# A change to a kernel

A Trainium2 kernel in raw Bass. Each change is traced through the code before it is run; then its result is given, and at the end why.

## The inputs

From the reference program:

~~~python
D_MODEL = 1024
BATCH = 1
SEQ = 256
DEPTH = 2
N_MIXERS = 2
N_GDN_LAYERS = (DEPTH + 1) // 2
N_SB_LAYERS = DEPTH // 2
GDN_HEAD_DIM = 128
GDN_QK_HEADS = D_MODEL // 128
GDN_V_HEADS = 2 * GDN_QK_HEADS
GDN_KEY_DIM = GDN_QK_HEADS * GDN_HEAD_DIM
GDN_VAL_DIM = GDN_V_HEADS * GDN_HEAD_DIM
GDN_CONV_K = 4
GDN_CONV_DIM = 2 * GDN_KEY_DIM + GDN_VAL_DIM
GDN_IN_DIM = GDN_CONV_DIM + GDN_VAL_DIM + 2 * GDN_V_HEADS
GDN_CHUNK = 64
SB_HEAD_DIM = 128
SB_HEADS = D_MODEL // SB_HEAD_DIM
SB_DIM = SB_HEADS * SB_HEAD_DIM
SB_BLOCK = 128
FF_DIM = 7 * D_MODEL // 2
N_EXPERTS = 8
TOP_K = 2
DEEPNORM_ALPHA = (2.0 * DEPTH) ** 0.25
DEEPNORM_BETA = (8.0 * DEPTH) ** -0.25
LN_EPS = 1e-5
RMS_EPS = 1e-6
kernel_name = 'hybrid_gdn_stickbreak_moe_deepnorm'
~~~

The reference program's inputs, by name, type and shape:

~~~text
x: float32 [1, 256, 1024]
gdn_w_in: float32 [1, 1024, 6176]
gdn_conv_w: float32 [1, 4, 4096]
gdn_a_log: float32 [1, 16]
gdn_dt_bias: float32 [1, 16]
gdn_norm_w: float32 [1, 128]
gdn_w_out: float32 [1, 2048, 1024]
sb_w_in: float32 [1, 1024, 3072]
sb_w_out: float32 [1, 1024, 1024]
ffn_w_gate: float32 [1, 1024, 3584]
ffn_w_up: float32 [1, 1024, 3584]
ffn_w_down: float32 [1, 3584, 1024]
moe_router: float32 [1, 1024, 8]
moe_w_gate: float32 [1, 8, 1024, 3584]
moe_w_up: float32 [1, 8, 1024, 3584]
moe_w_down: float32 [1, 8, 3584, 1024]
ln_g: float32 [2, 2, 1024]
ln_b: float32 [2, 2, 1024]
~~~

## The kernel

This version passes the check below. Parts that the changes do not touch are left out, as marked.

~~~python
from contextlib import ExitStack
import concourse.bass as bass
from concourse import mybir
ALU = mybir.AluOpType
ACT = mybir.ActivationFunctionType
AX_X = mybir.AxisListType.X
F32 = mybir.dt.float32
F32R = mybir.dt.float32r
I32 = mybir.dt.int32
ds = bass.ds
P = 128
SEQ = 256
NT = SEQ // P
D = 1024
KD = D // P
# ... lines 16 to 24 left out
FF = 3584
FC = FF // 512
NE = 8
TOPK = 2
SBH = 8
MAX_OVER = 3
ROUNDS = NE + MAX_OVER + 1
# ... lines 32 to 44 left out
SBIN_UNITS = 12
SBOUT_UNITS = 4
U_OUT = A_UNITS
U_FFN = U_OUT + OUT_UNITS
U_SBIN = U_FFN + FFN_UNITS
U_SBOUT = U_SBIN + SBIN_UNITS
U_MOE = U_SBOUT + SBOUT_UNITS
# ... lines 52 to 64 left out
class Stages:
    def __init__(self, sem, names, lead=False):
        self.sem = sem
        self.names = list(names)
        self.lead = len(self.names) if lead else 0
        assert len(set(self.names)) == len(self.names)
    def after(self, name, turn=0):
        return turn * len(self.names) + self.names.index(name) + 1 + self.lead
def hybrid_trunk(nc, x, gdn_w_in, gdn_conv_w, gdn_a_log, gdn_dt_bias, gdn_norm_w, gdn_w_out,
                 sb_w_in, sb_w_out, ffn_w_gate, ffn_w_up, ffn_w_down,
                 moe_router, moe_w_gate, moe_w_up, moe_w_down, ln_g, ln_b, out):
    with ExitStack() as ctx:
        def sb(name, shape, dt=F32, where=ctx):
            return where.enter_context(nc.sbuf_tensor(name, shape, dt))
        def sem(name):
            return ctx.enter_context(nc.semaphore(name))
# ... lines 81 to 83 left out
        X = sb("X", [P, NT, D])
        cst = sb("cst", [P, 7, P])
        IDENT, LE, GT, LT, NGE, ONES, NONES = (cst[:, i, :] for i in range(7))
        iota = sb("iota", [P, P])
        tokid = sb("tokid", [P, NT])
        zeros = sb("zeros", [P, 256], F32R)
        rw = sb("rw", [P, KD, NE])
        rwh = sb("rwh", [P, KD, NE], F32R)
        rwl = sb("rwl", [P, KD, NE], F32R)
# ... lines 93 to 97 left out
        ps = ctx.enter_context(nc.psum_tensor("ps", [P, 8, 512], F32))
# ... lines 99 to 106 left out
        pa = ExitStack()
# ... lines 108 to 142 left out
        xTh = sb("xTh", [P, KD, SEQ], F32R, xs)
        xTl = sb("xTl", [P, KD, SEQ], F32R, xs)
# ... lines 145 to 147 left out
        xeh = sb("xeh", [P, KD, P], F32R, late)
        xel = sb("xel", [P, KD, P], F32R, late)
# ... lines 150 to 163 left out
        fm = ExitStack()
        w_hi_more = sb("w_hi_more", [P, DEEP - SPLIT, UNIT], F32R, fm)
        w_lo_more = sb("w_lo_more", [P, DEEP - SPLIT, UNIT], F32R, fm)
        rows_in = sb("rows_in", [P, D], F32, fm)
# ... lines 168 to 172 left out
        rt = {n: sb("rt_" + n, [P, NT, NE], F32, fm) for n in
# ... lines 174 to 176 left out
        rs = {n: sb("rs_" + n, [P, NT, 1], F32, fm) for n in
              ("m1", "i1", "m2", "i2", "df", "ex", "sm")}
        ov = sb("ov", [P, NE], F32, fm)
        ovp = sb("ovp", [P, NE], F32, fm)
        base = sb("base", [P, NE], F32, fm)
        over_at = sb("over_at", [P, NE], F32, fm)
        before = sb("before", [P, NE, NE], F32, fm)
        ovb = sb("ovb", [P, NE, NE], F32, fm)
        ind = sb("ind", [P, MAX_OVER, NE], F32, fm)
        slots = sb("slots", [P, TOPK, NT], F32, fm)
        sloti = sb("sloti", [P, TOPK * NT], I32, fm)
# ... lines 188 to 193 stand in the diff
        by_slot = nc.dram_tensor("by_slot", (ROUNDS * P, D), F32, kind="Internal").ap()
        meta_by_slot = nc.dram_tensor("meta_by_slot", (ROUNDS * P, 2), F32, kind="Internal").ap()
        raw_in = [sem(f"raw_in{i}") for i in range(RAW)]
        hi_done = sem("hi_done")
# ... lines 198 to 201 left out
        zeroed, sent, meta_sent, meta_in, rows_sem = (sem(n) for n in ("zeroed", "sent", "meta_sent", "meta_in", "rows_sem"))
# ... lines 203 to 208 left out
        xt_pe, xt_hi, xt_lo = sem("xt_pe"), sem("xt_hi"), sem("xt_lo")
        gdn_in = [sem(f"gdn_in{i}") for i in range(GRAW)]
        x_back = sem("x_back")
        S_pe = Stages(sem("S_pe"), ["cw", "baT", "ba", "gl"])
        S_act = Stages(sem("S_act"), ["bah", "eb", "ax", "ex", "ea", "ln", "eg", "kd", "sk"])
        S_dve = Stages(sem("S_dve"), ["bal", "cw", "baT", "ba", "xdt", "b1", "sp", "g", "neg", "kdc"])
# ... lines 215 to 233 left out
        ln_dve = [Stages(sem(f"ln_dve{k}"), [n for n in ("r0", "sa0", "sb0", "ag0", "r1", "rc0", "g0", "b0",
                                                         "sa1", "sb1", "ag1", "rc1", "g1", "b1")])
                  for k in range(4)]
        ln_act = [Stages(sem(f"ln_act{k}"), ["sd0", "sd1"]) for k in range(4)]
        y_done = sem("y_done")
        names = ("t", "s", "hh", "h", "hl")
        dense = {n: sem("dense_" + n) for n in names}
        moe = {n: sem("moe_" + n) for n in names}
        v_copied, q_copied, k_copied = sem("v_copied"), sem("q_copied"), sem("k_copied")
        score_done, abs_done, decay_done, log_done, plus_done, plus_cut = (
# ... lines 244 to 254 stand in the diff
        K_dve = Stages(sem("K_dve"), ["l0", "l1"])
        back_done, yh_done, yl_done, scattered = sem("back_done"), sem("yh_done"), sem("yl_done"), sem("scattered")
        def cols(w, half, c0):
            return w[half * 512:(half + 1) * 512, ds(c0, 512)].rearrange("(k p) n -> p k n", p=P)
# ... lines 259 to 266 left out
        def units(j, turn=0):
            return j + 6 * turn + 1 + CREDIT
# ... lines 269 to 276 left out
        def _(sp):
            def load(j, turn, src, k):
                sp.wait_ge(lo_done, units(j - (RAW if j >= U_FFN else GRAW), turn))
                sp.dma_start(raw_slot(j).rearrange("p (k n) -> p k n", k=k), src).then_inc(raw_sem(j), 16)
            for t in range(NT):
                sp.dma_start(X[:, t], x[0, t * P:(t + 1) * P, :]).then_inc(x_in[t], 16)
# ... lines 283 to 285 left out
            for c, (kind, i) in enumerate(CHUNKS):
# ... lines 287 to 289 left out
                if c == 6:
                    sp.wait_ge(cst_step, CST)
                    for b in range(ROUNDS):
                        sp.dma_start(by_slot[b * P:(b + 1) * P, :].rearrange("p (a n) -> p a n", n=256),
                                     zeros[:].bitcast(F32).unsqueeze(1).broadcast_to([P, 4, 256])).then_inc(zeroed, 16)
# ... lines 295 to 298 left out
            sp.wait_ge(w_done, 1)
            sp.wait_ge(diag_done, 4)
            sp.wait_ge(sqo_done, 2 * NG)
            for t in range(NT):
                sp.dma_start(X[:, t], x[0, t * P:(t + 1) * P, :]).then_inc(x_back, 16)
            sp.wait_ge(AV_done, NG)
            def chunk(base, turn, wg, wu, wd, c):
                for i, w in enumerate((wg, wu)):
                    for half in range(2):
                        load(base + 4 + 2 * i + half, turn + c, cols(w, half, (c + 1) * 512), 4)
                for half in range(2):
                    load(base + 8 + half, turn + c, rows(wd, c * 512 + half * 256), 2)
# ... lines 311 to 333 left out
            def slot_rows(r):
                sp.wait_ge(K_pe.sem, K_pe.after("x1", r - 1))
                sp.dma_start(rows_in[:], by_slot[ds(r * P, P), :]).then_inc(rows_sem, 16)
            def expert(r, e):
                wg, wu, wd = weights(e)
                first_chunk(U_MOE, FC * r, wg, wu)
                with sp.Fori(0, FC - 1) as c:
                    chunk(U_MOE, FC * r, wg, wu, wd, c)
                slot_rows(r + 1)
# ... lines 343 to 356 stand in the diff
            sp.wait_ge(R_dve.sem, R_dve.after("ni"))
            n = sp.value_load(idi[0:1, 0:1], min_val=NE, max_val=NE + MAX_OVER)
            with sp.If(n > NE):
                with sp.Fori(NE, n) as r:
                    e = sp.value_load(idi[0:1, ds(r - (NE - 1), 1)], min_val=0, max_val=NE - 1)
                    expert(r, e)
            for j in (U_MOE, U_MOE + 1):
                sp.wait_ge(lo_done, units(j - RAW, FC * n))
                sp.dma_start(raw_slot(j)[:, 0:NE], moe_router[0, 0:P, :]).then_inc(raw_sem(j), 16)
            for t in range(NT):
                sp.wait_ge(ln_dve[3].sem, ln_dve[3].after(f"b{t}"))
                sp.dma_start(out[0, t * P:(t + 1) * P, :], X[:, t]).then_inc(out_done, 16)
            sp.wait_ge(out_done, 16 * NT)
        @block.gpsimd
        def _(pool):
# ... lines 372 to 399 left out
            for t, half in PASSES:
                for gr in (2 * half, 2 * half + 1):
                    nc.gpsimd.tensor_tensor(et[:, group(t, gr), :], LE.unsqueeze(1).broadcast_to([P, HPG, P]),
                                            g[:, t, HPG * gr:HPG * gr + HPG].unsqueeze(2).broadcast_to([P, HPG, P]),
                                            ALU.mult).then_inc(seg_done, 1)
            for p, (t, half) in enumerate(PASSES):
                for s, gr in enumerate((2 * half, 2 * half + 1)):
# ... lines 407 to 413 left out
                    nc.gpsimd.tensor_tensor(e, e, cc[:, t, HPG * gr:HPG * gr + HPG].unsqueeze(2).broadcast_to([P, HPG, P]),
                                            ALU.mult).then_inc(mask_done, 1)
            pool.wait_ge(packed, 4)
            for j in range(SUB - 1):
# ... lines 418 to 427 left out
                nc.gpsimd.tensor_tensor(rest, rest, tmp, ALU.subtract).then_inc(sub_step, 1)
# ... lines 429 to 444 left out
            pool.wait_ge(R_dve.sem, R_dve.after("si"))
# ... lines 446 to 450 left out
            pool.wait_ge(R_dve.sem, R_dve.after("p2"))
# ... lines 452 to 459 left out
        def _(act):
# ... lines 461 to 470 left out
            def hi(j, turn=0):
                act.wait_ge(raw_sem(j), raw_count(j, turn))
                if j < U_MOE + SPLIT and isinstance(turn, int) and turn == 0:
                    act.wait_ge(unit_used, units(j - SPLIT))
                elif j < U_MOE + DEEP and isinstance(turn, int) and turn == 0:
                    act.wait_ge(mixed, SBH // 2)
                else:
                    act.wait_ge(unit_used, units(j - (DEEP if j >= U_MOE else SPLIT), turn))
                nc.scalar.activation(unit_hi(j), raw_slot(j), ACT.Copy).then_inc(hi_done, 1)
            def transposed(k, t, th, banks):
                for half in range(2):
                    act.wait_ge(xt_pe, 4 * k + 2 * t + half + 1)
# ... lines 483 to 494 stand in the diff
                act.dma_start(lnrow[:, 1, :], ln_b[k // 2, k % 2].partition_broadcast(P)).then_inc(ln_in, 16)
            for t in range(NT):
                transposed(0, t, xT0h, (4, 6))
            def first_tap(n):
# ... lines 499 to 503 left out
                act.wait_ge(unit_used, units(2 * c + 1))
# ... lines 505 to 523 left out
            def gate(i):
                c = ZS[i]
                act.wait_ge(unit_used, units(2 * c + 1))
# ... lines 527 to 557 left out
            nc.scalar.activation(onepeb[:], ba[:, :, 0:VH], ACT.Exp, scale=-1.0).then_inc(S_act.sem, 1)
# ... lines 559 to 561 left out
            nc.scalar.activation(axdt[:], axdt[:], ACT.Exp, scale=-1.0).then_inc(S_act.sem, 1)
            nc.scalar.activation(negA[:], negA[:], ACT.Exp).then_inc(S_act.sem, 1)
            act.wait_ge(S_act.sem, S_act.after("ex"))
# ... lines 565 to 576 left out
            nc.scalar.activation(eg1[:], ps[:, 7, 0:VH], ACT.Exp).then_inc(S_act.sem, 1)
            nc.scalar.activation(kdec[:], ps[:, 7, VH:2 * VH], ACT.Exp).then_inc(S_act.sem, 1)
# ... lines 579 to 588 left out
            nc.scalar.activation(rwh[:], rw[:], ACT.Copy).then_inc(R_act.sem, 1)
# ... lines 590 to 726 left out
            def silu(S, n, gate, hs, banks):
                act.wait_ge(unit_used, gate)
                act.wait_ge(S["t"], n + 1)
                nc.scalar.activation(hs[:], ps[:, banks, :], ACT.Silu).then_inc(S["s"], 1)
            def hidden(S, n, hTh, banks):
                act.wait_ge(S["t"], n + 2)
                nc.scalar.activation(hTh[:].rearrange("p t m d -> p t (m d)"), ps[:, banks, :], ACT.Copy).then_inc(S["hh"], 1)
# ... lines 734 to 759 left out
            def values(i):
                act.wait_ge(unit_used, units(U_SBIN + (11 if i else 1)))
                bank = 0 if i else 4
                nc.scalar.activation(vs[:, :, 512 * i:512 * i + 512], ps[:, bank:bank + 2, :], ACT.Copy).then_inc(v_copied, 1)
            def queries(i):
                act.wait_ge(unit_used, units(U_SBIN + (7 if i else 3)))
# ... lines 766 to 768 left out
            def exponential(p):
# ... lines 770 to 772 left out
                nc.scalar.activation(pair(spl, p), pair(spl, p), ACT.Exp, scale=-1.0).then_inc(decay_done, 1)
# ... lines 774 to 776 left out
            def weights(p):
                act.wait_ge(capped, p + 1)
                nc.scalar.activation(pair(spl, p), pair(spl, p), ACT.Exp).then_inc(prob_done, 1)
# ... lines 780 to 810 left out
            weights(2)
            weights(3)
            hi(U_SBIN + 15)
            mixed_high(2)
# ... lines 815 to 827 stand in the diff
                    nc.scalar.activation(xeh[:, 4 * half:4 * half + 4, :].rearrange("p k s -> p (k s)"), ps[:, half, :],
                                         ACT.Copy).then_inc(K_act.sem, 1)
            def output_hi(r):
                act.wait_ge(scattered, r + 1)
                act.wait_ge(unit_used, units(U_MOE + 5, FC * r + FC - 1))
                nc.scalar.activation(Yh[:], ps[:, 2:4, :].rearrange("p b n -> p (b n)"), ACT.Copy,
                                     scale=meta[:, ds(r, 1), 0:1].rearrange("p a b -> p (a b)")).then_inc(yh_done, 1)
            def chunk(n, gate, turn, before_silu=None, ahead=False):
                if not ahead:
                    hi(U_MOE + 2, turn)
                    hi(U_MOE + 3, turn)
                if before_silu:
                    before_silu()
                if not ahead:
                    hi(U_MOE + 4, turn)
                silu(moe, n, gate, hs1, slice(0, 1))
                for k in range(6 if ahead else 5, 8):
                    hi(U_MOE + k, turn)
                hidden(moe, n, hTh1, slice(1, 2))
            def round_(r, before_silu=None, ahead=False):
                chunk(FC * r, units(U_MOE + 1, FC * r), FC * r, before_silu, ahead)
                with act.Fori(1, FC) as c:
# ... lines 850 to 855 stand in the diff
            n = act.value_load(idi[0:1, 0:1], min_val=NE, max_val=NE + MAX_OVER)
            with act.Fori(1, n) as r:
                round_(r, lambda: output_hi(r - 1))
            output_hi(n - 1)
            layer_norm(3)
        @block.tensor
        def _(pe):
# ... lines 863 to 866 left out
            def split3(o, lh, ll, rh, rl, start, stop):
                nc.tensor.matmul(o, lh, rh, start=start, stop=False, skip_group_check=True)
                nc.tensor.matmul(o, lh, rl, start=False, stop=False, skip_group_check=True)
                return nc.tensor.matmul(o, ll, rh, start=False, stop=stop, skip_group_check=True)
            def stationary_first(bank, xh, xl):
# ... lines 872 to 879 left out
                pe.wait_ge(lo_done, units(0))
# ... lines 881 to 885 left out
            def stationary(j, half, bank, xh, xl, part):
                pe.wait_ge(lo_done, units(j))
# ... lines 888 to 904 left out
            def wide(j, turn, half, banks, xh, xl):
                pe.wait_ge(lo_done, units(j, turn))
# ... lines 907 to 909 left out
            def wide_first(j, k, banks, xh, xl, before=None):
                for t, bank in enumerate(banks):
                    if before:
                        before(t)
                    for half in range(2):
                        pe.wait_ge(xt_lo, 4 * k + 2 * t + half + 1)
                        if t == 0:
                            pe.wait_ge(lo_done, units(j + half))
# ... lines 918 to 920 left out
            def deep(j, turn, banks, lhs, start, stop, final=False):
                pe.wait_ge(lo_done, units(j, turn))
# ... lines 923 to 932 left out
            def transpose_x(banks, t, sem, value):
# ... lines 934 to 939 left out
            def transpose_normalized(k, banks):
                return lambda t: transpose_x(banks, t, ln_dve[k].sem, ln_dve[k].after(f"b{t}"))
# ... lines 942 to 944 left out
            def unit(j, part=(0, 1)):
# ... lines 946 to 961 left out
                if j < 2:
                    pe.wait_ge(xt_lo, 3 + j)
                if j == 0:
                    stationary_first(bank, xT0h, xT0l)
                elif kind == "z":
                    pe.wait_ge(lo_done, units(j))
# ... lines 968 to 1211 left out
            def ffn(base):
                S, g_banks, u_banks, y_banks = dense, (0, 1), (2, 3), (4, 6)
# ... lines 1214 to 1219 left out
                def chunk(j, turn, n, down):
                    pe.wait_ge(S["s"], n + 1)
                    if down:
                        wide(j, turn, 0, g_banks, xTh, xTl)
                        wide(j + 1, turn, 1, g_banks, xTh, xTl)
                    else:
                        wide_first(j, 1, g_banks, xTh, xTl, transpose_normalized(0, (2, 6)))
                    pe.wait_ge(S["h"], n + 1)
                    pe.wait_ge(S["hl"], n + 1)
                    wide(j + 2, turn, 0, u_banks, xTh, xTl)
                    wide(j + 3, turn, 1, u_banks, xTh, xTl)
                    if down:
                        down_units(j + 4, turn, n)
                    pe.wait_ge(S["h"], n + 2)
                    pe.wait_ge(S["hl"], n + 1)
                    turned_hidden(S, hs0, NT, u_banks)
# ... lines 1236 to 1309 left out
            mix(2)
            mix(3)
            for u in (1, 2, 3):
                project(u)
# ... lines 1314 to 1322 stand in the diff
                last = nc.tensor.transpose(ps[:, 1, t * NE:(t + 1) * NE], lgT[:, t * P:(t + 1) * P], IDENT[0:NE, 0:NE])
# ... lines 1324 to 1334 stand in the diff
            def expert_rows(r, half):
# ... lines 1336 to 1341 stand in the diff
                pe.wait_ge(yl_done, r + 1)
                for t in range(NT):
                    for half in range(2):
                        w = slice(half * 512, half * 512 + 512)
# ... lines 1346 to 1349 left out
                                                skip_group_check=True)
                last.then_inc(scattered, 1)
            def down_units(j, turn, n):
                pe.wait_ge(moe["hl"], n + 2)
# ... lines 1354 to 1360 stand in the diff
                for half in range(2):
# ... lines 1362 to 1369 stand in the diff
                with pe.Fori(0, FC - 1) as c:
                    n = n0 + c
                    pe.wait_ge(moe["s"], n + 2)
                    for half in range(2):
                        wide(U_MOE + 4 + half, n, half, (0,), xeh, xel)
                    pe.wait_ge(moe["hl"], n + 2)
                    for half in range(2):
                        wide(U_MOE + 6 + half, n, half, (1,), xeh, xel)
# ... lines 1378 to 1395 stand in the diff
                round_(r, lambda: scatter(r - 1))
            scatter(n - 1)
        @block.vector
        def _(dve):
# ... lines 1400 to 1404 left out
            def lo(j, turn=0):
                dve.wait_ge(hi_done, j + 6 * turn + 1)
                V.tensor_tensor(unit_lo(j), raw_slot(j), unit_hi(j).bitcast(F32),
                                ALU.subtract).then_inc(lo_done, 1)
            def transposed(k, t, th, tl, banks):
                for half in range(2):
                    dve.wait_ge(xt_hi, 4 * k + 2 * t + half + 1)
# ... lines 1412 to 1418 stand in the diff
                        dve.wait_ge(scattered, n + 1)
                    elif t == 0:
                        dve.wait_ge(y_done, k + 1)
                    else:
                        dve.wait_ge(unit_used, units(y_unit))
                    V.scalar_tensor_tensor(out=X[:, t], in0=X[:, t], scalar=ALPHA,
                                           in1=ps[:, y_banks[t]:y_banks[t] + 2, :].rearrange("p b n -> p (b n)"),
                                           op0=ALU.mult, op1=ALU.add).then_inc(L.sem, 1)
                def statistics(t):
                    dve.wait_ge(L.sem, L.after(f"r{t}"))
                    for h in range(2):
                        V.bn_stats(stats[:, t, h, :], X[:, t, h * 512:(h + 1) * 512]).then_inc(L.sem, 1)
                    dve.wait_ge(L.sem, L.after(f"sb{t}"))
                    V.bn_aggr(mv[:, t, :], stats[:, t]).then_inc(L.sem, 1)
                def scaled(t):
                    dve.wait_ge(A.sem, A.after(f"sd{t}"))
                    V.reciprocal(rstd[:, t], sdev[:, t]).then_inc(L.sem, 1)
                    V.scalar_tensor_tensor(out=X[:, t], in0=X[:, t], scalar=mv[:, t, 0:1], in1=lnrow[:, 0, :],
                                           op0=ALU.subtract, op1=ALU.mult).then_inc(L.sem, 1)
                    dve.wait_ge(L.sem, L.after(f"g{t}"))
                    V.scalar_tensor_tensor(out=X[:, t], in0=X[:, t], scalar=rstd[:, t], in1=lnrow[:, 1, :],
                                           op0=ALU.mult, op1=ALU.add).then_inc(L.sem, 1)
                residual(0)
                statistics(0)
                residual(1)
# ... lines 1444 to 1452 stand in the diff
                transposed(0, t, xT0h, xT0l, (4, 6))
            def convolve(n):
                c = CONVS[n]
                kind, i = CHUNKS[c]
                tile, bank = CHUNK_COL[kind] // P + 4 * i, CHUNK_BANK[c]
                cacc = cacc_qk[:, n % 2] if n < 4 else cacc_v[n % 2]
                for s, j in ((1, 2), (2, 1), (3, 0)):
                    for m in range(4):
# ... lines 1461 to 1466 left out
                        V.scalar_tensor_tensor(out=cacc[:, m, s:], in0=src[:, 0:SEQ - s], scalar=w, in1=cacc[:, m, s:],
                                               op0=ALU.mult, op1=ALU.add).then_inc(conv_done, 1)
# ... lines 1469 to 1472 left out
            def denominators(half):
# ... lines 1474 to 1479 left out
                V.tensor_tensor(den[:, :, v], den[:, :, v], onepeb[:, :, v], ALU.mult).then_inc(den_done, 1)
                dve.wait_ge(den_done, 3 * half + 2)
                V.reciprocal(cc[:, :, v], den[:, :, v]).then_inc(den_done, 1)
# ... lines 1483 to 1486 left out
            def lower(p):
                t, half = PASSES[p]
                for s in range(2):
# ... lines 1490 to 1492 left out
                    V.tensor_tensor(by_pair(tt[:, gr, :]), by_pair(et[:, gr, :]),
                                    pairs(ps[:, 6 + p % 2, 2 * s * P:2 * (s + 1) * P]), ALU.mult).then_inc(lower_done, 1)
            def attention(p):
                t, half = PASSES[p]
                dve.wait_ge(kq_done, p + 1)
                for s in range(2):
                    gr = group(t, 2 * half + s)
                    V.tensor_tensor(by_pair(et[:, gr, :]), by_pair(et[:, gr, :]),
                                    pairs(ps[:, 4 + p, 2 * s * P:2 * (s + 1) * P]), ALU.mult).then_inc(attn_done, 1)
            def v_scaled(gr):
# ... lines 1503 to 1505 left out
                for t in range(NT):
                    V.tensor_tensor(by_pair(vh[:, gr, t]), by_pair(ps[:, bank + t, :].rearrange("p (h d) -> p h d", d=P)),
                                    sk[:, t, QPG * gr:QPG * gr + QPG].unsqueeze(2).unsqueeze(3)
                                    .broadcast_to([P, QPG, 2, P]), ALU.mult).then_inc(vh_done, 1)
# ... lines 1510 to 1514 left out
            V.tensor_tensor(bal[:], baw, bah[:].bitcast(F32), ALU.subtract).then_inc(S_dve.sem, 1)
# ... lines 1516 to 1518 left out
            V.tensor_copy(baT, ps[0:32, 6, 0:SEQ]).then_inc(S_dve.sem, 1)
# ... lines 1520 to 1529 left out
            V.tensor_scalar(onepeb[:], onepeb[:], 1.0, None, ALU.add).then_inc(S_dve.sem, 1)
# ... lines 1531 to 1533 left out
            dve.wait_ge(S_dve.sem, S_dve.after("sp"))
            V.scalar_tensor_tensor(out=g[:], in0=xdt[:], scalar=-1.0, in1=negA[:].unsqueeze(1).broadcast_to([P, NT, VH]),
                                   op0=ALU.mult, op1=ALU.mult).then_inc(S_dve.sem, 1)
# ... lines 1537 to 1545 left out
            V.tensor_scalar(neg1[:], eg1[:], -1.0, None, ALU.mult).then_inc(S_dve.sem, 1)
            dve.wait_ge(den_done, 6)
            V.tensor_tensor(kdec[:], kdec[:], cc[:, 0, :], ALU.mult).then_inc(S_dve.sem, 1)
# ... lines 1549 to 1576 left out
            dve.wait_ge(R_act.sem, R_act.after("rwh"))
            V.tensor_tensor(rwl[:], rw[:], rwh[:].bitcast(F32), ALU.subtract).then_inc(R_dve.sem, 1)
# ... lines 1579 to 1587 left out
            V.tensor_scalar(qe[:].rearrange("p t (h r) -> p t h r", r=2), ssqq[:].unsqueeze(3).broadcast_to([P, NT, QK, 2]),
                            P * RMS_EPS, P * RMS_EPS * RMS_EPS, ALU.mult, ALU.add).then_inc(qe_done, 1)
            dd = slice(96, P)
            dve.wait_ge(x32_done, 2)
            V.tensor_scalar(y32[dd].rearrange("p h c -> p (h c)"), ps[dd, 6:8, :].rearrange("p b n -> p (b n)"), -1.0, None,
                            ALU.mult).then_inc(y32_done, 1)
# ... lines 1594 to 1648 left out
            def out_lo(c):
                dve.wait_ge(oth_done, c + 1)
                V.tensor_tensor(oTl[:, c % 4].rearrange("p a b -> p (a b)"), ps[:, 2 + c % 2, :],
                                oTh[:, c % 4].rearrange("p a b -> p (a b)").bitcast(F32), ALU.subtract).then_inc(otl_done, 1)
# ... lines 1653 to 1698 left out
            def hidden(S, n, up, hs, banks):
                dve.wait_ge(unit_used, up)
                dve.wait_ge(S["s"], n + 2)
                V.tensor_tensor(hs[:], hs[:], ps[:, banks, :], ALU.mult).then_inc(S["h"], 1)
            def hidden_lo(S, n, hTh, hTl, banks):
                dve.wait_ge(S["hh"], n + 2)
                V.tensor_tensor(hTl[:].rearrange("p t m d -> p t (m d)"), ps[:, banks, :],
                                hTh[:].rearrange("p t m d -> p t (m d)").bitcast(F32), ALU.subtract).then_inc(S["hl"], 1)
# ... lines 1707 to 1724 left out
            def keys(i):
                dve.wait_ge(unit_used, units(U_SBIN + (9 if i else 5)))
# ... lines 1727 to 1735 left out
            def softplus(p):
# ... lines 1737 to 1740 left out
                V.tensor_tensor(diagonal(p), diagonal(p), for_diag, ALU.mult).then_inc(plus_cut, 1)
# ... lines 1742 to 1744 left out
            def weights(p):
                dve.wait_ge(prob_done, p + 1)
                V.tensor_tensor(diagonal(p), diagonal(p), for_diag, ALU.mult).then_inc(prob_cut, 1)
# ... lines 1748 to 1775 left out
            weights(2)
            weights(3)
            lo(U_SBIN + 15)
            mixed_low(2)
# ... lines 1780 to 1786 stand in the diff
            def experts(v):
                return v.broadcast_to([P, NT, NE])
            first = iota[:, 0:NE]
            step("z", V.memset(ids[:], 0.0))
            step("bf", V.tensor_tensor(before[:], first.unsqueeze(1).broadcast_to([P, NE, NE]),
                                       first.unsqueeze(2).broadcast_to([P, NE, NE]), ALU.is_lt))
            step("ba", V.tensor_scalar(base[:], first, -float(P), float(P * (NE - 1)), ALU.mult, ALU.add))
            lo(U_MOE + 2)
            dve.wait_ge(R_pe.sem, R_pe.after("lgT"))
            step("lgT", V.tensor_copy(lgT, ps[0:NE, 0, 0:SEQ]))
            idx = iota[:, 0:NE].unsqueeze(1).broadcast_to([P, NT, NE])
            dve.wait_ge(R_pe.sem, R_pe.after("lg"))
            step("lg", V.tensor_copy(rt["lg"][:].rearrange("p t e -> p (t e)"), ps[:, 1, 0:NT * NE]))
            for k, (lg, m, eq, ca, i_, rest) in enumerate((("lg", "m1", "eq1", "ca", "i1", "l2"),
                                                           ("l2", "m2", "eq2", "c2", "i2", None))):
                step(m, V.tensor_reduce(rs[m][:], rt[lg][:], AX_X, ALU.max))
                step(eq, V.tensor_tensor(rt[eq][:], rt[lg][:], experts(rs[m][:]), ALU.is_ge))
                step(ca, V.scalar_tensor_tensor(out=rt[ca][:], in0=rt[eq][:], scalar=-99.0, in1=idx, op0=ALU.mult,
                                                op1=ALU.add))
                step(i_, V.tensor_reduce(rs[i_][:], rt[ca][:], AX_X, ALU.min))
                step(f"oh{k + 1}", V.tensor_tensor(oh[:, k], rt[ca][:], experts(rs[i_][:]), ALU.is_equal))
                if rest:
# ... lines 1809 to 1820 stand in the diff
                                              op1=ALU.add))
            step("pa", V.scalar_tensor_tensor(out=rt["past"][:], in0=rank, scalar=float(P), in1=each(over_at[:]),
                                              op0=ALU.is_ge, op1=ALU.mult))
            step("st", V.scalar_tensor_tensor(out=rt["slot"][:], in0=idx, scalar=float(P), in1=rank, op0=ALU.mult,
                                              op1=ALU.add))
            step("ss", V.tensor_tensor(rt["slot"][:], rt["slot"][:], rt["past"][:], ALU.add))
# ... lines 1827 to 1855 stand in the diff
                                ALU.is_equal).then_inc(back_done, 1)
                dve.wait_ge(yh_done, r + 1)
                V.scalar_tensor_tensor(out=Yl[:], in0=ps[:, 2:4, :].rearrange("p b n -> p (b n)"),
                                       scalar=meta[:, ds(r, 1), 0:1].rearrange("p a b -> p (a b)"), in1=Yh[:].bitcast(F32),
                                       op0=ALU.mult, op1=ALU.subtract).then_inc(yl_done, 1)
            def chunk(n, up, turn, before_hidden=None, ahead=False):
                if not ahead:
                    lo(U_MOE + 2, turn)
                    lo(U_MOE + 3, turn)
                if before_hidden:
                    before_hidden()
                if not ahead:
                    lo(U_MOE + 4, turn)
                    lo(U_MOE + 5, turn)
                hidden(moe, n, up, hs1, slice(1, 2))
                lo(U_MOE + 6, turn)
# ... lines 1872 to 1885 stand in the diff
            with dve.Fori(1, n) as r:
                round_(r, lambda: output_lo(r - 1))
            output_lo(n - 1)
            layer_norm(3, (4, 6), None)
# ... lines 1890 to 1905 left out
~~~

## The check

Each version is built for the chip and then run in the instruction-level simulator with its race detector on. The run must end, and the outputs must be finite and agree with the reference within bounds. A version can fail by a data race, a semaphore race, a deadlock, NaN or inf, wrong values, a read of memory that it has not written, or a refusal by the build. The simulator fills memory that was never written with NaN and refuses most reads of bytes that still belong to an earlier tile. The race detector takes semaphore waits and drains, with what follows from them, as order. Queue order serves between TensorE's matmuls and transposes, except in the row-tile case below; on another engine it does not order a compute instruction's write after an earlier compute instruction's read, whatever the distance. It also counts as data races, when nothing orders them, two engines on one PSUM bank and 32-partition quadrant, reads included; two matmuls from different row tiles of one tiling mode into one bank and quadrant; and two Pool instructions in which different Q7 cores both read or both write the same 16 partitions, the cores being counted from each operand's start partition. A wait on an engine's compute instruction covers its earlier compute instructions. Most reads of SBUF or PSUM bytes last written under another tensor's name are refused, padding included.

## Change 1, to the kernel above

~~~diff
--- before.py
+++ after.py
@@ -188,6 +188,9 @@
         metas = sb("metas", [P, TOPK, NT, 2], F32, fm)
         meta = sb("meta", [P, ROUNDS, 2], F32, fm)
         lgT = hs1[0:NE, 0, 0:SEQ]
+        far = sb("far", [P, NT], F32, fm)
+        at0 = sb("at0", [P, NT], F32, fm)
+        pick = sb("pick", [P, NT, P], F32, fm)
         ids = sb("ids", [P, 4], F32, fm)
         idi = sb("idi", [P, 4], I32, fm)
         fm.close()
@@ -244,11 +247,11 @@
             sem(n) for n in ("score_done", "abs_done", "decay_done", "log_done", "plus_done", "plus_cut"))
         later_done, capped, prob_done, prob_cut, mixed, mixed_hi, mixed_lo = (
             sem(n) for n in ("later_done", "capped", "prob_done", "prob_cut", "mixed", "mixed_hi", "mixed_lo"))
-        R_pe = Stages(sem("R_pe"), ["lgT", "lg", "rk"])
+        R_pe = Stages(sem("R_pe"), ["lgT", "lg", "rk", "tot"])
         R_act = Stages(sem("R_act"), ["rwh", "ex"])
         R_dve = Stages(sem("R_dve"), ["rwl", "z", "bf", "ba", "lgT", "lg", "m1", "eq1", "ca", "i1", "oh1", "l2",
-                                      "m2", "eq2", "c2", "i2", "oh2", "mask", "df", "ov", "ovb", "ovp", "oa", "pa", "st",
-                                      "ss", "os", "sl", "si", "td0", "td1", "sm", "p1", "p2",
+                                      "m2", "eq2", "c2", "i2", "oh2", "mask", "far", "at0", "pick0", "pick1", "df", "ov", "ovb",
+                                      "ovp", "oa", "pa", "st", "ss", "os", "sl", "si", "td0", "td1", "sm", "p1", "p2",
                                       "in", "im", "pi", "ii", "no", "nc", "ni"])
         K_pe = Stages(sem("K_pe"), ["x0", "x1"])
         K_act = Stages(sem("K_act"), ["h0", "h1"])
@@ -343,14 +346,12 @@
                 last_down(U_MOE, FC * r, wd)
             wg, wu, wd = weights(0)
             first_chunk(U_MOE, 0, wg, wu)
-            chunk(U_MOE, 0, wg, wu, wd, 0)
+            with sp.Fori(0, FC - 1) as c:
+                chunk(U_MOE, 0, wg, wu, wd, c)
             sp.wait_ge(sent, 16 * TOPK * NT)
-            sp.dma_start(rows_in[:], by_slot[0:P, :]).then_inc(rows_sem, 16)
+            slot_rows(1)
             sp.wait_ge(meta_sent, 16 * TOPK * NT)
             sp.dma_start(meta[:], meta_by_slot.rearrange("(r p) c -> p r c", p=P)).then_inc(meta_in, 16)
-            with sp.Fori(1, FC - 1) as c:
-                chunk(U_MOE, 0, wg, wu, wd, c)
-            slot_rows(1)
             last_down(U_MOE, 0, wd)
             with sp.Fori(1, NE) as e:
                 expert(e, e)
@@ -483,12 +484,15 @@
                     nc.scalar.activation(th[:, 4 * half:4 * half + 4, t * P:(t + 1) * P],
                                          ps[:, banks[t] + half, :].rearrange("p (k s) -> p k s", s=P),
                                          ACT.Copy).then_inc(xt_hi, 1)
-            def layer_norm(k, th=None, banks=None):
+            def layer_norm(k, th=None, banks=None, both_first=False):
                 nc.scalar.activation(warm[:, k], rw[:, 0, 0:1], ACT.Sqrt, scale=0.0)
                 for t in range(NT):
                     act.wait_ge(ln_dve[k].sem, ln_dve[k].after(f"ag{t}"))
                     nc.scalar.activation(sdev[:, t], mv[:, t, 1:2], ACT.Sqrt, bias=LN_EPS).then_inc(ln_act[k].sem, 1)
-                    if th is not None:
+                    if th is not None and not both_first:
+                        transposed(k + 1, t, th, banks)
+                if both_first:
+                    for t in range(NT):
                         transposed(k + 1, t, th, banks)
             def load_ln(k):
                 act.dma_start(lnrow[:, 0, :], ln_g[k // 2, k % 2].partition_broadcast(P)).then_inc(ln_in, 16)
@@ -815,13 +819,11 @@
             mixed_high(3)
             hi(U_MOE)
             hi(U_MOE + 1)
-            layer_norm(2, xTh, (2, 6))
+            layer_norm(2, xTh, (2, 6), True)
             act.wait_ge(ln_dve[2].sem, ln_dve[2].after("b1"))
             load_ln(3)
             for k in range(2, 6):
                 hi(U_MOE + k)
-            act.wait_ge(R_dve.sem, R_dve.after("df"))
-            nc.scalar.activation(rs["ex"][:], rs["df"][:], ACT.Exp).then_inc(R_act.sem, 1)
             def expert_rows(r):
                 for half in range(2):
                     act.wait_ge(K_pe.sem, K_pe.after(f"x{half}", r))
@@ -850,6 +852,8 @@
                     chunk(FC * r + c, units(U_MOE - 1, FC * r + c), FC * r + c)
                 expert_rows(r + 1)
             expert_rows(0)
+            act.wait_ge(R_dve.sem, R_dve.after("df"))
+            nc.scalar.activation(rs["ex"][:], rs["df"][:], ACT.Exp).then_inc(R_act.sem, 1)
             round_(0, ahead=True)
             act.wait_ge(meta_in, 16)
             act.wait_ge(R_dve.sem, R_dve.after("ni"))
@@ -1314,9 +1318,12 @@
             for t in range(NT):
                 transpose_normalized(2, (2, 6))(t)
             pe.wait_ge(R_dve.sem, R_dve.after("rwl"))
-            pe.wait_ge(xt_lo, 16)
-            for k in range(KD):
-                last = split3(ps[0:NE, 0, 0:SEQ], rwh[:, k, :], rwl[:, k, :], xTh[:, k, :], xTl[:, k, :], k == 0, k == KD - 1)
+            for t in range(NT):
+                pe.wait_ge(xt_lo, 4 * (3 + t))
+                w = slice(t * P, (t + 1) * P)
+                for k in range(KD):
+                    last = split3(ps[0:NE, 0, w], rwh[:, k, :], rwl[:, k, :], xTh[:, k, w], xTl[:, k, w], k == 0 and t == 0,
+                                  k == KD - 1)
             last.then_inc(R_pe.sem, 1)
             pe.wait_ge(R_dve.sem, R_dve.after("lgT"))
             for t in range(NT):
@@ -1324,11 +1331,11 @@
             last.then_inc(R_pe.sem, 1)
             pe.wait_ge(R_dve.sem, R_dve.after("mask"))
             mask = rt["mask"]
-            nc.tensor.matmul(ps[:, 1, 0:NE], LT, mask[:, 0, :], start=True, stop=True)
-            nc.tensor.matmul(ps[:, 1, NE:2 * NE], LT, mask[:, 1, :], start=True, stop=False)
-            nc.tensor.matmul(ps[:, 1, NE:2 * NE], ONES, mask[:, 0, :], start=False, stop=True)
-            nc.tensor.matmul(ps[:, 1, 2 * NE:3 * NE], ONES, mask[:, 0, :], start=True, stop=False)
-            nc.tensor.matmul(ps[:, 1, 2 * NE:3 * NE], ONES, mask[:, 1, :], start=False, stop=True).then_inc(R_pe.sem, 1)
+            nc.tensor.matmul(ps[:, 2, 0:NE], LT, mask[:, 0, :], start=True, stop=True)
+            nc.tensor.matmul(ps[:, 2, NE:2 * NE], LT, mask[:, 1, :], start=True, stop=False)
+            nc.tensor.matmul(ps[:, 2, NE:2 * NE], ONES, mask[:, 0, :], start=False, stop=True).then_inc(R_pe.sem, 1)
+            nc.tensor.matmul(ps[:, 3, 0:NE], ONES, mask[:, 0, :], start=True, stop=False)
+            nc.tensor.matmul(ps[:, 3, 0:NE], ONES, mask[:, 1, :], start=False, stop=True).then_inc(R_pe.sem, 1)
             def clear(banks):
                 for bank in banks:
                     nc.tensor.matmul(ps[:, bank, 0:2], zeros[:, 0:P], zeros[:, 0:2], start=True, stop=True)
@@ -1336,6 +1343,13 @@
                 for k in range(4):
                     c = (4 * half + k) * P
                     last = nc.tensor.transpose(ps[:, half, k * P:(k + 1) * P], rows_in[:, c:c + P], IDENT)
+                last.then_inc(K_pe.sem, 1)
+            def first_rows(half):
+                for k in range(4):
+                    c = (4 * half + k) * P
+                    for t in range(NT):
+                        last = nc.tensor.matmul(ps[:, half, k * P:(k + 1) * P], X[:, t, c:c + P], pick[:, t, :], start=t == 0,
+                                                stop=t == NT - 1)
                 last.then_inc(K_pe.sem, 1)
             def scatter(r):
                 pe.wait_ge(back_done, r + 1)
@@ -1354,7 +1368,7 @@
                 for half in range(2):
                     deep(j + half, turn, (2,),
                          lambda t, k: (hTh1[:, t, 2 * half + k, :], hTl1[:, t, 2 * half + k, :]), False, False)
-            def round_(r, before_turn=None):
+            def round_(r, before_turn):
                 pe.wait_ge(K_act.sem, K_act.after("h1", r))
                 pe.wait_ge(K_dve.sem, K_dve.after("l1", r))
                 n0 = FC * r
@@ -1362,8 +1376,7 @@
                     wide(U_MOE + half, n0, half, (0,), xeh, xel)
                 for half in range(2):
                     wide(U_MOE + 2 + half, n0, half, (1,), xeh, xel)
-                if before_turn:
-                    before_turn()
+                before_turn()
                 clear((2, 3))
                 pe.wait_ge(moe["h"], n0 + 2)
                 turned_hidden(moe, hs1, 1, (1,))
@@ -1378,18 +1391,17 @@
                     down_units(U_MOE + 8, n, n)
                     pe.wait_ge(moe["h"], n + 3)
                     turned_hidden(moe, hs1, 1, (1,))
-                pe.wait_ge(rows_sem, 16 * (r + 2))
+                pe.wait_ge(rows_sem, 16 * (r + 1))
                 pe.wait_ge(moe["s"], n0 + FC + 1)
                 expert_rows(r + 1, 0)
                 pe.wait_ge(moe["hl"], n0 + FC + 1)
                 expert_rows(r + 1, 1)
                 down_units(U_MOE + 4, n0 + FC - 1, n0 + FC - 1)
             clear(range(4, 8))
-            pe.wait_ge(rows_sem, 16)
-            pe.wait_ge(R_dve.sem, R_dve.after("mask"))
+            pe.wait_ge(R_dve.sem, R_dve.after("pick1"))
             for half in range(2):
-                expert_rows(0, half)
-            round_(0)
+                first_rows(half)
+            round_(0, lambda: pe.wait_ge(R_dve.sem, R_dve.after("st")))
             pe.wait_ge(R_dve.sem, R_dve.after("ni"))
             n = pe.value_load(idi[0:1, 0:1], min_val=NE, max_val=NE + MAX_OVER)
             with pe.Fori(1, n) as r:
@@ -1412,7 +1424,7 @@
                     v = (slice(None), slice(4 * half, 4 * half + 4), slice(t * P, (t + 1) * P))
                     V.tensor_tensor(tl[v], ps[:, banks[t] + half, :].rearrange("p (k s) -> p k s", s=P),
                                     th[v].bitcast(F32), ALU.subtract).then_inc(xt_lo, 1)
-            def layer_norm(k, y_banks, y_unit, th=None, tl=None, banks=None):
+            def layer_norm(k, y_banks, y_unit, th=None, tl=None, banks=None, both_first=False):
                 L, A = ln_dve[k], ln_act[k]
                 def residual(t):
                     if y_unit is None:
@@ -1444,9 +1456,11 @@
                 dve.wait_ge(ln_in, 32 * (k + 1))
                 scaled(0)
                 statistics(1)
-                if th is not None:
+                if th is not None and not both_first:
                     transposed(k + 1, 0, th, tl, banks)
                 scaled(1)
+                if both_first:
+                    transposed(k + 1, 0, th, tl, banks)
                 if th is not None:
                     transposed(k + 1, 1, th, tl, banks)
             for t in range(NT):
@@ -1780,7 +1794,14 @@
             mixed_low(3)
             lo(U_MOE)
             lo(U_MOE + 1)
-            layer_norm(2, (0, 4), U_SBOUT + SBOUT_UNITS - 1, xTh, xTl, (2, 6))
+            layer_norm(2, (0, 4), U_SBOUT + SBOUT_UNITS - 1, xTh, xTl, (2, 6), True)
+            def expert_rows(r):
+                for half in range(2):
+                    dve.wait_ge(K_act.sem, K_act.after(f"h{half}", r))
+                    v = slice(4 * half, 4 * half + 4)
+                    V.tensor_tensor(xel[:, v, :].rearrange("p k s -> p (k s)"), ps[:, half, :],
+                                    xeh[:, v, :].rearrange("p k s -> p (k s)").bitcast(F32), ALU.subtract)\
+                     .then_inc(K_dve.sem, 1)
             def step(name, ins):
                 ins.then_inc(R_dve.sem, 1)
                 dve.wait_ge(R_dve.sem, R_dve.after(name))
@@ -1809,12 +1830,20 @@
                     step(rest, V.scalar_tensor_tensor(out=rt[rest][:], in0=oh[:, k], scalar=-3.0e38, in1=rt[lg][:],
                                                       op0=ALU.mult, op1=ALU.add))
             step("mask", V.tensor_tensor(rt["mask"][:], oh[:, 0], oh[:, 1], ALU.add))
-            step("df", V.tensor_tensor(rs["df"][:], rs["m2"][:], rs["m1"][:], ALU.subtract))
             def each(v):
                 return v.unsqueeze(1).broadcast_to([P, NT, NE])
-            rank = ps[:, 1, 0:NT * NE].rearrange("p (t e) -> p t e", e=NE)
+            rank = ps[:, 2, 0:NT * NE].rearrange("p (t e) -> p t e", e=NE)
+            step("far", V.tensor_scalar(far[:], rt["mask"][:, :, 0], -4.0 * SEQ, 4.0 * SEQ, ALU.mult, ALU.add))
             dve.wait_ge(R_pe.sem, R_pe.after("rk"))
-            step("ov", V.tensor_scalar(ov[:], ps[:, 1, NT * NE:(NT + 1) * NE], float(P), None, ALU.is_gt))
+            step("at0", V.tensor_tensor(at0[:], far[:], rank[:, :, 0], ALU.add))
+            for t in range(NT):
+                step(f"pick{t}", V.tensor_scalar(pick[:, t, :], iota[:], at0[:, t:t + 1], None, ALU.is_equal))
+            step("df", V.tensor_tensor(rs["df"][:], rs["m2"][:], rs["m1"][:], ALU.subtract))
+            lo(U_MOE + 3)
+            expert_rows(0)
+            lo(U_MOE + 4)
+            dve.wait_ge(R_pe.sem, R_pe.after("tot"))
+            step("ov", V.tensor_scalar(ov[:], ps[:, 3, 0:NE], float(P), None, ALU.is_gt))
             step("ovb", V.tensor_tensor(ovb[:], before[:], ov[:].unsqueeze(1).broadcast_to([P, NE, NE]), ALU.mult))
             step("ovp", V.tensor_reduce(ovp[:], ovb[:], AX_X, ALU.add))
             step("oa", V.scalar_tensor_tensor(out=over_at[:], in0=ovp[:], scalar=float(P), in1=base[:], op0=ALU.mult,
@@ -1827,29 +1856,23 @@
             step("os", V.tensor_tensor(ohs[:], oh[:], rt["slot"][:].unsqueeze(1).broadcast_to([P, TOPK, NT, NE]), ALU.mult))
             step("sl", V.tensor_reduce(slots[:], ohs[:], AX_X, ALU.add))
             step("si", V.tensor_copy(sloti[:], slots[:].rearrange("p k t -> p (k t)")))
-            for k in range(TOPK):
-                step(f"td{k}", V.tensor_copy(metas[:, k, :, 1], tokid[:]))
-            dve.wait_ge(R_act.sem, R_act.after("ex"))
-            step("sm", V.tensor_scalar(rs["sm"][:], rs["ex"][:], 1.0, None, ALU.add))
-            step("p1", V.reciprocal(metas[:, 0, :, 0:1], rs["sm"][:]))
-            step("p2", V.tensor_tensor(metas[:, 1, :, 0:1], rs["ex"][:], metas[:, 0, :, 0:1], ALU.mult))
-            def by_extra(v):
-                return v.unsqueeze(1).broadcast_to([P, MAX_OVER, NE])
-            step("in", V.tensor_tensor(ind[:], by_extra(ovp[:]), iota[:, 0:MAX_OVER].unsqueeze(2)
-                                       .broadcast_to([P, MAX_OVER, NE]), ALU.is_equal))
-            step("im", V.tensor_tensor(ind[:], ind[:], by_extra(ov[:]), ALU.mult))
-            step("pi", V.tensor_tensor(ind[:], ind[:], by_extra(first), ALU.mult))
-            step("ii", V.tensor_reduce(ids[:, 1:1 + MAX_OVER], ind[:], AX_X, ALU.add))
-            step("no", V.tensor_reduce(ids[:, 0:1], ov[:], AX_X, ALU.add))
-            step("nc", V.tensor_scalar(ids[:, 0:1], ids[:, 0:1], float(NE), None, ALU.add))
-            step("ni", V.tensor_copy(idi[:], ids[:]))
-            def expert_rows(r):
-                for half in range(2):
-                    dve.wait_ge(K_act.sem, K_act.after(f"h{half}", r))
-                    v = slice(4 * half, 4 * half + 4)
-                    V.tensor_tensor(xel[:, v, :].rearrange("p k s -> p (k s)"), ps[:, half, :],
-                                    xeh[:, v, :].rearrange("p k s -> p (k s)").bitcast(F32), ALU.subtract)\
-                     .then_inc(K_dve.sem, 1)
+            def gates():
+                for k in range(TOPK):
+                    step(f"td{k}", V.tensor_copy(metas[:, k, :, 1], tokid[:]))
+                dve.wait_ge(R_act.sem, R_act.after("ex"))
+                step("sm", V.tensor_scalar(rs["sm"][:], rs["ex"][:], 1.0, None, ALU.add))
+                step("p1", V.reciprocal(metas[:, 0, :, 0:1], rs["sm"][:]))
+                step("p2", V.tensor_tensor(metas[:, 1, :, 0:1], rs["ex"][:], metas[:, 0, :, 0:1], ALU.mult))
+                def by_extra(v):
+                    return v.unsqueeze(1).broadcast_to([P, MAX_OVER, NE])
+                step("in", V.tensor_tensor(ind[:], by_extra(ovp[:]), iota[:, 0:MAX_OVER].unsqueeze(2)
+                                           .broadcast_to([P, MAX_OVER, NE]), ALU.is_equal))
+                step("im", V.tensor_tensor(ind[:], ind[:], by_extra(ov[:]), ALU.mult))
+                step("pi", V.tensor_tensor(ind[:], ind[:], by_extra(first), ALU.mult))
+                step("ii", V.tensor_reduce(ids[:, 1:1 + MAX_OVER], ind[:], AX_X, ALU.add))
+                step("no", V.tensor_reduce(ids[:, 0:1], ov[:], AX_X, ALU.add))
+                step("nc", V.tensor_scalar(ids[:, 0:1], ids[:, 0:1], float(NE), None, ALU.add))
+                step("ni", V.tensor_copy(idi[:], ids[:]))
             def output_lo(r):
                 dve.wait_ge(scattered, r + 1)
                 V.tensor_scalar(back[:], tokens[:], meta[:, ds(r, 1), 1:2].rearrange("p a b -> p (a b)"), None,
@@ -1872,14 +1895,14 @@
                 lo(U_MOE + 7, turn)
                 hidden_lo(moe, n, hTh1, hTl1, slice(1, 2))
             def round_(r, before_hidden=None, ahead=False):
-                chunk(FC * r, units(U_MOE + 3, FC * r), FC * r, before_hidden, ahead)
+                chunk(FC * r, units(U_MOE + 3, FC * r), FC * r, None if ahead else before_hidden, ahead)
+                if ahead:
+                    before_hidden()
                 with dve.Fori(1, FC) as c:
                     chunk(FC * r + c, units(U_MOE + 1, FC * r + c), FC * r + c)
                 expert_rows(r + 1)
-            for k in range(3, 6):
-                lo(U_MOE + k)
-            expert_rows(0)
-            round_(0, ahead=True)
+            lo(U_MOE + 5)
+            round_(0, gates, ahead=True)
             dve.wait_ge(meta_in, 16)
             dve.wait_ge(tokens_done, 1)
             n = dve.value_load(idi[0:1, 0:1], min_val=NE, max_val=NE + MAX_OVER)
~~~

### Trace

1. Hunks in order.
- SBUF gains `far` and `at0` (8 B per partition each) and `pick` (2*128*4 = 1024 B), all in `fm`.
- `R_pe` gains `tot`; `R_dve` gains `far, at0, pick0, pick1` before `df`.
- SP runs all FC-1 = 6 chunks of round 0, then waits `sent` and calls `slot_rows(1)`; the direct load of slot 0 rows is gone.
- ACT `layer_norm` gets `both_first`, used for k=2; `ex` moves behind `expert_rows(0)`.
- PE router matmuls split by token tile, with wait `4 * (3 + t)`; ranks move to bank 2, totals to bank 3; `first_rows` builds round 0 rows from `X` and `pick`; `rows_sem` drops to `16 * (r + 1)`; `round_` always calls `before_turn`.
- DVE mirrors `both_first`, computes `far`, `at0`, `pick`, does `expert_rows(0)` early, and moves the gate steps into `gates()` inside round 0.

2. `R_dve` order. Code order after `mask`: far, at0, pick0, pick1, df, ov, ovb, ovp, oa, pa, st, ss, os, sl, si, then td0, td1, sm, p1, p2, in, im, pi, ii, no, nc, ni. The list has the same sequence, so every `after(name)` is the count reached by its own step.

3. `rows_sem`. `slot_rows(1)` makes 16, and the end of round 0 waits `16 * (0 + 1)` = 16. `expert(1, 1)` ends in `slot_rows(2)`, making 32; round 1 waits 32. Last round n-1 waits 16*n, produced by `slot_rows(n)`. `slot_rows(1)` waits K_pe `after("x1", 0)` = 2, which `first_rows(1)` supplies. The counts agree.

4. Is there a cycle through SP's longer loop? SP's six chunks need `lo_done` progress, so DVE must pass `ov`..`si` and enter round 0. Those steps need R_pe `tot` and K_act h0, h1. K_act needs `first_rows`, which needs `pick1`; none needs `sent` or a later SP load beyond units U_MOE+3..5. `gates()` needs R_act `ex`; ACT issues it after `expert_rows(0)` and before its round 0, with `df` already stepped by DVE. PE's round 0 waits `st`, which DVE issues before round 0. SP's `sent` follows `si`, and `meta_sent` follows `p2`, both reachable. No cycle is visible.

5. Banks 2 and 3 for ranks and totals. Before them, tile 0's transposes sat there (banks (2, 6): tile 0 in 2 and 3, tile 1 in 6 and 7). The rank matmuls wait `mask`, and DVE reached `mask` after both of its `transposed(3, ...)` calls, each half of which waited `xt_hi`. So ACT's and DVE's reads have ended. DVE reads bank 2 in `at0`, `pa`, `st`, bank 3 in `ov`. PE writes bank 3 while DVE may read bank 2: different banks. `clear((2, 3))` stands behind the `st` wait, which covers every rank and total read.

6. Banks 0 and 1 for `first_rows`. DVE read bank 0 for `lgT` and bank 1 for `lg`, both before `pick1`, which PE waits for. The accumulation groups are each finished within their 128 columns before the next starts, so a later `start` clearing bits of the bank harms nothing. `X` and `pick` are F32 SBUF operands, `pick` written by both pick steps under its own name.

7. Values of `pick`. With mask 1, far = -1024 + 1024 = 0 and at0 = rank; with mask 0, at0 is at least 1024 and matches no iota entry of 0..127. Ranks from 128 up match none either. Slot s of expert 0 receives exactly the token of rank s, and empty slots get zero, as `by_slot` held.

8. Router matmul flags. `start` is true only at k=0, t=0. That clears the bits of bank 0 in quadrant 0; t=1 writes columns 128..255 whose bits are clear, so its first matmul overwrites. This agrees with the PSUM page of the Trainium skill on two groups in one bank with disjoint columns.

9. The router matmul wait. PE:
`pe.wait_ge(xt_lo, 4 * (3 + t))`, giving 12 for t=0 and 16 for t=1. How far has DVE come at 12? Transposition k raises `xt_lo` once per half per tile; the count of a finished half is `4 * k + 2 * t + half + 1`, as in `wide_first`. `layer_norm(2, ...)` calls `transposed(k + 1, ...)` with k+1 = 3. Tile 0's halves bring 13 and 14, tile 1's 15 and 16. The value 12 is the end of k=2, the attention layer's input. So the t=0 wait is already satisfied before any of the new tile 0 is written. The old wait, 16, covered all four halves.

10. Does something else order it? The preceding PE work is `transpose_normalized(2, (2, 6))(t)`. Tile 1's transpose waits `ln_dve[2]` `b1`. On DVE, `scaled(1)` issues b1, and under `both_first` only after that comes `transposed(k + 1, 0, th, tl, banks)`. The low parts of tile 0 are thus written after b1, so waiting b1 gives no cover. ACT's copies into `xTh` follow `ag1`, `sd1` and `xt_pe` counts 13 and 14; nothing makes PE wait for them. The wait on `rwl` is the first `R_dve` count, set far earlier. The body of `transpose_x` is left out, but the only semaphore and value among its visible arguments are those of `ln_dve`, and it runs before the matmuls as the producer that ACT must follow.

11. Consequence. PE issues `split3(ps[0:NE, 0, w], rwh..., xTh[:, k, w], xTl[:, k, w], ...)` with w = 0:128 right after the tile 1 transposes. Concurrently ACT writes `xTh[:, 0:4, 0:128]` and `xTh[:, 4:8, 0:128]` from banks 2 and 3, and DVE writes `xTl` on the same columns. Neither write is ordered before or after the read. The t=1 matmuls at 16 are safe, but they come later and do not protect t=0. Bytes there were written earlier under the same names for k=2, so no unwritten read arises; stale numbers would only be a second symptom.

12. Remaining places. The moved `expert_rows(0)` on DVE waits K_act h0 and h1 before reading banks 0 and 1, and PE's round 0 waits K_act and K_dve before writing bank 0. `lo(U_MOE + 3)`, `+4`, `+5` keep their order. The allocation total of `fm` cannot be formed from the printed lines; the three new tensors hold 1040 B.

13. Weighing. The slot, rank and loop changes hold together. The router's first tile reads `xTh` and `xTl` behind a threshold two short (12 where tile 0 ends at 14), and no other wait closes it. The forecast is a data race between the PE read and the ACT or DVE write, ahead of any wrong routing it might cause.

Verdict before the run: it fails with a data race (chance of passing: 4 in 100).

### Result

The version failed with a data race.

~~~text
RaceCondition: Single-core race (core 0)
READ(xTh) without proper synchronization with prior op WRITE(xTh) which is Activation instruction #343, but this READ is only synchronized with Activation instructions through #342.
Prior Instruction I-1547 : ACT Activation wait:S[xt_pe]>=13 out=[dt.float32r@xTh_set:[[2048, 128], [256, 4], [1, 128]]] in=[dt.float32@ps_set+1024:[[4096, 128], [1, 512]], 0, 1, 0] func=ActivationFunctionType.Copy  update:S[xt_hi]++1
Current Instruction I-4754 :  PE Matmult wait:S[xt_lo]>=12 out=[dt.float32@ps_set:[[4096, 8], [1, 128]]] in=[dt.float32r@xTh_set:[[2048, 128], [1, 128]], dt.float32r@rwh_set:[[64, 128], [1, 8]]] start_tensor_calc=True stop_tensor_calc=False tile_size=(128, 32) tile_position=(0, 0) 
~~~

## Trying a fix

Step 9 found this fault. The read is PE I-4754, waiting `xt_lo` >= 12; the write is ACT #343, I-1547, copying bank 2 into `xTh` after `xt_pe` >= 13. PE is ordered only through #342. Tile t needs `4 * 3 + 2 * t + 2`: 14, then 16.

~~~diff
--- before.py
+++ after.py
@@ -1320,5 +1320,5 @@
             pe.wait_ge(R_dve.sem, R_dve.after("rwl"))
             for t in range(NT):
-                pe.wait_ge(xt_lo, 4 * (3 + t))
+                pe.wait_ge(xt_lo, 4 * 3 + 2 * t + 2)
                 w = slice(t * P, (t + 1) * P)
                 for k in range(KD):
~~~

Count 14 means both halves of tile 0 have their low parts, and each subtraction waited `xt_hi`, so the ACT copies are covered too. Count 16 stays for tile 1. Both counts come from DVE before it waits for `lgT`, so no cycle arises. The remaining risk is a second fault hidden so far: where `pick` lies in SBUF, the split accumulation group, or the moved round 0 steps, whose visible waits hold. Chance of passing: 84 in 100.

The patched version passed the check.

The run confirms that 14 and 16 order tile 0's and tile 1's reads for this check; the patched version was not run on a chip. The patch cures the fault: it adds only the order that tile 0 lacked, and tile 0's matmuls can still start before tile 1's low parts are done, so no part of the change is given up. The SBUF place of `pick`, the split group and the moved steps passed together; none was tested alone.

## Why change 1 failed

The deciding rule, from the code, is that the wait must reach the producer's last increment for the bytes read, unless something else orders those writes before the read. Before the change one wait for 16, the last increment of both tiles, stood in front of all the router matmuls. The Trainium skill's architecture page calls unsynchronised access by independent engines a real hazard, so a chip can read old or half-written `xTh` or `xTl` and route tokens wrongly (not run on a chip).

The trace in hindsight. The forecast of the trace was right. Step 9 decided it; step 10 ruled out `b1` as cover, and step 11 named the ACT write that the message reports.

One small false step: step 3 says that `expert(1, 1)` "ends in `slot_rows(2)`", but `last_down` follows it; the counts 16 and 32 stand.

Step 7 takes the contents of `iota` from left-out lines, step 10 the body of `transpose_x`, and step 11 the earlier k = 2 writes of `xTh` and `xTl`. The patched version changes only the router wait, and its pass bears out, for this check and for the hunks taken together, steps 2 to 8 and 12 on the stage order, `rows_sem` counts, the loop cycle, banks 0 to 3, `pick` and the start flags.

To carry over. When one wait on a running semaphore is split by tile, list the counts that the producer reaches for each tile and check that each new threshold is at least the last of that tile's increments, unless another wait gives the order. A higher threshold is also safe if the producer can reach it without the waiting engine. Here tile 0 adds 2 per set, not 4, so the wait must be for at least 14, not 12.
